# A change to a kernel

A Trainium2 kernel in raw Bass. Each change is traced through the code before it is run; then its result is given, and at the end why.

## The inputs

From the reference program:

~~~python
D_MODEL = 1024
BATCH = 1
SEQ = 256
DEPTH = 2
CHUNK = 64
N_META = 16
D_MIX = D_MODEL
D_POOL = D_MIX // 4
D_CONV = D_MIX // 4
D_RET = D_MIX - D_POOL - D_CONV
POOL_WINDOWS = (2, 4, 8, 16)
N_POOL_GROUPS = len(POOL_WINDOWS)
POOL_GROUP = D_POOL // N_POOL_GROUPS
CONV_WIDTH = 31
RET_HEADS = 4
RET_HEAD_DIM = D_RET // RET_HEADS
ROPE_BASE = 10000.0
D_FF = ((8 * D_MODEL // 3 + 63) // 64) * 64
D_IN = D_POOL + 2 * D_CONV + 4 * D_RET
DEEPNORM_ALPHA = (2.0 * DEPTH) ** 0.25
DEEPNORM_BETA = (8.0 * DEPTH) ** -0.25
LN_EPS = 1e-5
GRID_W = 64
CTX_LEN = 256
EPS = 1e-6
NEG_INF = -1e30
NA_HEADS = 8
NA_HEAD_DIM = 64
NA_WIN_ROWS = 8
NA_WIN_COLS = 16
NA_WIDTH = NA_HEADS * NA_HEAD_DIM
ML_HEADS = 4
ML_HEAD_DIM = 128
ML_WIDTH = ML_HEADS * ML_HEAD_DIM
ML_CHUNK = 128
ML_CONV = 3
ML_GATES = 4 * ML_HEADS
EVEN_IN = 3 * NA_WIDTH + 4 * ML_WIDTH + ML_GATES
EVEN_OUT = NA_WIDTH + ML_WIDTH
MLA_HEADS = 16
MLA_NOPE = 64
MLA_ROPE = 32
MLA_V = 64
MLA_Q_RANK = 256
FFN_CONV = 3
def setup_inputs(seed=0):
    out = dict(first_inputs(seed))
    for name, value in second_inputs(seed + 1).items():
        if name != "x":
            out[name + "_2"] = value
    return out
def setup_inputs(seed=0):
    import zlib
    import numpy as np
    out = dict(_drawn_inputs(seed))
    spreads = {}
    factors = {'pool_scale': 5.704,
     'conv_db': 8.0,
     'conv_ln_g': 5.882,
     'conv_ln_b': 8.0,
     'ret_gn_g': 5.728,
     'ffn_conv_b_2': 4.321,
     'ev_conv_b_2': 8.0,
     'ev_rpb_2': 8.0,
     'od_q_norm_g_2': 8.0,
     'od_kv_norm_g_2': 3.17}
    for name, (base, spread) in spreads.items():
        noise = np.random.default_rng([zlib.crc32(name.encode()), seed]).standard_normal(out[name].shape)
        drawn = base * np.exp(spread * noise) if base else spread * noise
        out[name] = jnp.asarray(drawn.astype(out[name].dtype))
    for name, factor in factors.items():
        out[name] = (out[name] * factor).astype(out[name].dtype)
    return out
~~~

## The kernel

This version passes the check below. Parts that the changes do not touch are left out, as marked.

~~~python
import math
from contextlib import ExitStack
import numpy as np
import concourse.bass as bass
from concourse import mybir
ALU = mybir.AluOpType
ACT = mybir.ActivationFunctionType
AX = mybir.AxisListType
F32 = mybir.dt.float32
F32R = mybir.dt.float32r
P = 128
D = 1024
CT = D // P
META = 16
SEQ = 256
CTX = 256
L1 = META + SEQ
# ... lines 18 to 25 left out
RH = 4
# ... lines 27 to 37 left out
POOL_STEPS = 9
# ... lines 39 to 55 left out
V_LNG, V_LNB, V_PS, V_DW, V_DB, V_CG, V_CB, V_GN = 0, 24, 48, 50, 112, 114, 116, 118
NV = 122
def build(nc, A, out):
    with ExitStack() as ctx:
        def sem(name):
            return ctx.enter_context(nc.semaphore(name))
# ... lines 62 to 78 left out
        VEC = small.put("VEC", [NV])
# ... lines 80 to 84 left out
        MOD = MODF[:, :, :].rearrange("p (l m) g -> p l m g", l=DEPTH)
# ... lines 86 to 89 left out
        EPS5 = small.put("EPS5", [1])
# ... lines 91 to 93 left out
        X = place("X", "X", 0, [CT, L2])
        XL = X[:, :, X0:L2]
        norm = Row("N")
        PL = norm.put("PL", [CT, L1])
        XHI1 = norm.put("XHI1", [CT, L1], F32R)
        SLF = place("N", "SLF", CT * L1, [CT, L1])
        XLO1 = norm.put("XLO1", [CT, L1], F32R)
        SUM1 = norm.put("SUM1", [2, L1])
        MH = norm.put("MH", [L1])
# ... lines 103 to 106 left out
        T1 = place("N", "T1", 0, [2, L1])
        T2 = place("N", "T2", 2 * L1, [2, L1])
# ... lines 109 to 114 left out
        QK = mixg.put("QK", [8, L1])
        SLM = place("G", "SLM", 0, [CT, L1])
        V1 = mixg.put("V1", [3, 512])
        OT = mixg.put("OT", [RH, L1])
        GS = mixg.put("GS", [RH, L1])
        ST = mixg.put("ST", [2, 3, L1])
        OSQ = mixg.put("OSQ", [RH, L1])
        GSTD = mixg.put("GSTD", [L1])
        CSG = mixg.put("CSG", [2, L1])
        CY = mixg.put("CY", [2, L1])
        ACC = mixg.put("ACC", [2, L1])
# ... lines 126 to 130 left out
        IC = mixb.put("IC", [2, L1])
        PW = mixb.put("PW", [2, P])
        PWC = mixb.put("PWC", [4, P])
        XP = mixb.put("XP", [2, 16 + L1])
        YPH = place("B", "YPH", mixb.at, [2, L1], F32R)
        YPL = place("B", "YPL", mixb.at + 2 * L1, [2, L1], F32R)
        PT_ = [mixb.put(f"PT{n}", [2, 16 + L1]) for n in range(4)]
        WN = mixb.put("WN", [2, L1])
        PM = mixb.put("PM", [2, L1])
        CSTD = mixb.put("CSTD", [L1])
# ... lines 141 to 205 left out
        PS = ctx.enter_context(nc.psum_tensor("PS", [P, 8, 512], F32))
# ... lines 207 to 221 left out
        def item(qk, keys, scale, v, rows, o, bias=None):
            return {"qk": qk, "keys": keys, "scale": scale, "v": v, "rows": rows, "out": o, "bias": bias}
        def na_item(h, t):
            q = slice(64 * (h % 2), 64 * (h % 2) + 64)
            keys = CTX if t < 2 else L2
            c = slice(P * (t % 2), P * (t % 2) + P)
# ... lines 228 to 231 left out
        def mla_item(h, t):
            q = slice(64 * (h % 2), 64 * (h % 2) + 64)
            c = slice(t * P, (t + 1) * P)
# ... lines 235 to 249 left out
        def tokens(q):
            return slice(META if q >= 4 else 0, L1)
# ... lines 252 to 260 left out
        w1_high, w1_split, unit1_done, tile_out = sem("w1_high"), sem("w1_split"), sem("unit1_done"), sem("tile_out")
# ... lines 262 to 264 left out
        in_mean, in_centred, in_squared, in_var = sem("in_mean"), sem("in_centred"), sem("in_squared"), sem("in_var")
        half_added, half_mean, half_copied, x_shifted = (sem("half_added"), sem("half_mean"), sem("half_copied"),
                                                         sem("x_shifted"))
        tile_taken, tile_squared, sum_added, square_added = (sem("tile_taken"), sem("tile_squared"), sem("sum_added1"),
                                                             sem("square_added"))
        ln_mean, ln_power, ln_dsq, ln_var = sem("ln_mean"), sem("ln_power"), sem("ln_dsq"), sem("ln_var")
# ... lines 271 to 278 stand in the diff
        xp_copied, pool_step, pooled = sem("xp_copied"), sem("pool_step"), sem("pooled")
        y_high, y_low, gs_done = sem("y_high"), sem("y_low"), sem("gs_done")
        cv_mean, cv_centred, cv_squared, cv_var, cv_std, cv_rstd, cv_normed, cv_silu, pw_done = (
            sem("cv_mean"), sem("cv_centred"), sem("cv_squared"), sem("cv_var"), sem("cv_std"), sem("cv_rstd"),
            sem("cv_normed"), sem("cv_silu"), sem("pw_done"))
        gn_var, gn_std, gn_rstd, gn_spread, gn_z, gn_y = (sem("gn_var"), sem("gn_std"), sem("gn_rstd"),
# ... lines 285 to 347 left out
        earlier = [max((m for m in range(n) if slot_of[m] == slot_of[n]), default=None) for n in range(UNITS)]
# ... lines 349 to 365 left out
        class Steps:
            def __init__(self, eng, s, base=0, total=None):
                self.eng, self.s, self.base, self.n, self.total = eng, s, base, 0, total
            def did(self, ins):
                self.n += 1
                ins.then_inc(self.s, 1)
                return ins
            def wait(self, back=0):
                self.eng.wait_ge(self.s, self.base + (self.n - back))
            def link(self, ins):
                self.did(ins)
                self.wait()
            def end(self):
                assert self.total is None or self.n == self.total, (self.n, self.total)
        def mm(pe, o, w, x, first, last):
            return pe.matmul(o, w, x, start=first, stop=last)
        def bc(t, n):
            return t.rearrange("p (o n) -> p o n", o=1).to_broadcast([P, n, t.shape[-1]])
        block = ctx.enter_context(nc.Block())
        @block.sync
        def _(sp):
            def load_unit(n, src):
# ... lines 388 to 391 left out
                sp.dma_start(RAW[:, slot_of[n], 0:w], src[:, 0:w]).then_inc(w1_loaded[slot_of[n]], 16)
# ... lines 393 to 419 left out
        def _(pool):
# ... lines 421 to 435 left out
            pool.memset(EPS5[:, :], 1e-5).then_inc(start_set, 1)
# ... lines 437 to 439 left out
            def add_halves(q):
                pool.wait_ge(ln_out, 8 * q + 8)
                tk = tokens(q)
                pool.tensor_tensor(SUM1[:, :, tk], XL[:, 0:2, tk], XL[:, 2:4, tk], ALU.add).then_inc(half_added, 1)
                for c in (2, 3):
                    pool.wait_ge(half_added, 3 * q + c - 1)
                    pool.tensor_tensor(SUM1[:, :, tk], SUM1[:, :, tk], XL[:, 2 * c:2 * c + 2, tk], ALU.add)\
                        .then_inc(half_added, 1)
            def shift_x(q):
                pool.wait_ge(half_copied, q + 1)
                tk = tokens(q)
                for c in range(4):
                    pool.tensor_tensor(PL[:, 2 * c:2 * c + 2, tk], XL[:, 2 * c:2 * c + 2, tk], bc(MH[:, tk], 2),
                                       ALU.subtract).then_inc(x_shifted, 1)
            def add_tiles(q):
                tk = tokens(q)
                s = SUM1[:, 0, tk]
                for j in range(1, 7):
# ... lines 458 to 460 left out
                    pool.tensor_tensor(s, PL[:, 0, tk] if j == 1 else s, PL[:, j, tk], ALU.add).then_inc(sum_added, 1)
            def ffn(l, b):
                i, q = 2 * l + b, 3 * l + 2 * b
                add_halves(q)
                for step in range(FFN_STEPS):
# ... lines 466 to 468 left out
                    if step == 6:
                        shift_x(q)
                        if i == 3:
                            pool.wait_ge(x_shifted, 4 * 6)
# ... lines 473 to 478 left out
            def mixer(l):
                q, base = 3 * l + 1, POOL_STEPS * l
                pool.wait_ge(ada_done, 6 * (2 * l + 1))
                for dst, src in ((RC[:, :], A["rope_c"]), (RS[:, :, :], A["rope_s"]), (DT[:, :, :, :], A["decay"]),
                                 (IC[:, :, :], A["inv_count"]), (PW[:, :, :], A["pool_w"][l, :, :, :]),
                                 (PWC[:, :, :], A["conv_pw"][l, :, :, :])):
                    pool.dma_start(dst, src).then_inc(tab1_loaded, 16)
                pool.wait_ge(tile_out, 8 * q)
                pool.memset(CP[:, :, 0:TAPS - 1], 0.0).then_inc(pads_set, 1)
# ... lines 488 to 513 stand in the diff
                        pool.wait_ge(tile_out, 8 * q + 8)
                    ada_load(12 * (2 * l + 1) + h)
            for l in range(DEPTH):
                ffn(l, 0)
                mixer(l)
                ffn(l, 1)
# ... lines 520 to 545 left out
            for odd in range(2):
                pool.wait_ge(pool2_step, QUERY_SET - 2 + odd)
                q = slice(64 * odd, 64 * odd + 64)
# ... lines 549 to 552 left out
            for n in range(2):
                pool.dma_start(BIASES[n][:, :, :, :, :], A["bias"][:, 4 * n:4 * n + 4, :, :, :]).then_inc(tab_loaded, 16)
# ... lines 555 to 575 left out
        def _(pe):
# ... lines 577 to 588 left out
            def two_units_first(n, e):
                tk = tokens(e) if e == 5 else slice(0, L1)
                for z in range(2):
                    pe.wait_ge(w1_split, n + z + 1)
# ... lines 593 to 606 left out
            def unit_tile(n, j, bank, hi, lo, tk=slice(0, L1)):
                for k in range(CT):
                    last = three(PS[:, bank, tk], n, j * CT + k, hi[:, k, tk], lo[:, k, tk], k == 0, k == CT - 1)
                return last
            def unit(n, bank, hi, lo, tk=slice(0, L1)):
                pe.wait_ge(w1_split, n + 1)
# ... lines 613 to 650 left out
            def ffn1(l, b):
# ... lines 652 to 655 left out
                for f in range(2, FT):
                    if f >= 3:
                        pe.wait_ge(gated, FT * i + f - 2)
                    unit(u0 + f, 2 * (f % 3), XHI1, XLO1, tk).then_inc(unit1_done, 1)
# ... lines 660 to 664 left out
                for d in range(DN_EARLY):
                    pe.wait_ge(w1_split, u0 + FT + d + 1)
                    pe.wait_ge(g_low, FT * i + 2 * d + 2)
                    for kk in range(2):
                        k = 2 * d + kk
                        for j in (6, 2, 3, 4, 5, 7, 0, 1):
                            if k == 0 and j == 6:
                                pe.wait_ge(half_copied, q + 1)
# ... lines 673 to 683 left out
                pe.wait_ge(w1_split, u0 + FFN_STEPS)
# ... lines 685 to 698 left out
            def mixer(l):
# ... lines 700 to 702 left out
                unit(u0 + 2, 4, XHI1, XLO1).then_inc(unit1_done, 1)
                pe.wait_ge(conv_in, l + 1)
                unit(u0 + 3, 0, XHI1, XLO1).then_inc(unit1_done, 1)
                mean_half(q)
                unit(u0 + 4, 2, XHI1, XLO1).then_inc(unit1_done, 1)
                pe.wait_ge(rotated, 4 * l + 1)
                unit(u0 + 5, 4, XHI1, XLO1).then_inc(unit1_done, 1)
                def token_major(n, bank):
                    pe.wait_ge(w1_split, n + 1)
                    for t, (c0, w) in enumerate(((0, P), (P, P), (2 * P, META))):
                        o = PS[0:w, bank + t // 2, 256 * (t % 2):256 * (t % 2) + 256]
                        for k in range(CT):
                            wh, wl = (t_[:, n % SLOTS, k * 256:(k + 1) * 256] for t_ in (WHI1, WLO1))
                            xh, xl = (t_[:, k, c0:c0 + w] for t_ in (XHI1, XLO1))
                            mm(pe, o, xh, wh, k == 0, False)
                            mm(pe, o, xh, wl, False, False)
# ... lines 719 to 735 stand in the diff
                    pe.wait_ge(v_centred, 2 * l + h // 2 + 1)
                    if h == 0:
                        pe.wait_ge(ada_taken, 4 * (2 * l + 1))
# ... lines 739 to 747 stand in the diff
                scores(0)
# ... lines 749 to 786 stand in the diff
                        last = mm(pe, PS[:, j, 0:L1], PWC[:, 2 * j + k, :], CY[:, k, :], k == 0, k == 1)
                last.then_inc(pw_done, 1)
                tk = tokens(q)
                def mixed(k):
                    return (YPH[:, k, tk], YPL[:, k, tk]) if k < 2 else (XHI1[:, k, tk], XLO1[:, k, tk])
                def out_blocks(k, tiles):
                    pe.wait_ge(y_low, 8 * l + k + 1)
                    hi, lo = mixed(k)
                    for j in tiles:
                        n = u0 + MIX_OUT0 + j // 2
                        last = three(PS[:, j, tk], n, (j % 2) * CT + k, hi, lo, k == 0,
# ... lines 798 to 800 left out
                for z in range(2):
                    pe.wait_ge(w1_split, u0 + MIX_OUT0 + z + 1)
                pe.wait_ge(gs_done, 2 * l + 2)
                out_blocks(0, (2, 3))
                out_blocks(1, (2, 3))
                pe.wait_ge(y_low, 8 * l + 4)
# ... lines 807 to 816 left out
                for z in range(2, 4):
                    pe.wait_ge(gn_y, 4 * l + 2 * z - 2)
                    pe.wait_ge(w1_split, u0 + MIX_OUT0 + z + 1)
                    for j in range(2):
                        for k in range(CT):
                            hi, lo = mixed(k)
                            last = three(PS[:, 2 * z + j, tk], u0 + MIX_OUT0 + z, j * CT + k, hi, lo, k == 0,
# ... lines 824 to 831 left out
            def split(n):
                pe.wait_ge(w1_split, highs[n])
# ... lines 834 to 962 left out
            def mlstm():
# ... lines 964 to 982 left out
                def values(n):
                    h, t = n // 4, n % 4
                    pe.wait_ge(ml_copied, n + 1)
                    if t == 0 and h >= 1:
                        pe.wait_ge(ml_out, h)
                    for j in range(ML_KEYS[t]):
                        last = mm(pe, PS[:, 7, t * P:(t + 1) * P], VM[:, j, h * P:(h + 1) * P], PTT[n % 2][:, j, :],
                                  j == 0, j == ML_KEYS[t] - 1)
                    last.then_inc(ml_pv, 1)
# ... lines 992 to 1029 left out
            def attend(items, base, probs, turned, banks, between=lambda n: None):
                def scores(n):
                    it = items[n]
                    if n >= len(banks):
                        pe.wait_ge(at_max, base + n - len(banks) + 1)
                        pe.wait_ge(at_exp, base + n - len(banks) + 1)
                    a, b = it["qk"]
                    o = PS[:, banks[n % len(banks)], :]
                    last = mm(pe, o[:, 0:it["keys"]], a, b, True, it["bias"] is None)
                    if it["bias"] is not None:
                        pe.wait_ge(tab_loaded, BIAS_LOADED)
                        last = mm(pe, o[:, CTX:L2], IDN8[:, :], it["bias"], False, True)
                    last.then_inc(at_scores, 1)
# ... lines 1043 to 1050 left out
                def values(n):
                    it = items[n]
                    pe.wait_ge(at_copied, base + n + 1)
                    if base + n >= 2:
                        pe.wait_ge(at_out, base + n - 1)
                    nk = it["keys"] // P
                    for j in range(nk):
                        last = mm(pe, PS[:, 6 + n % 2, 0:P], it["v"](j), turned[n % 2][:, j, :], j == 0, j == nk - 1)
                    last.then_inc(at_pv, 1)
# ... lines 1060 to 1085 left out
            def ffn_both():
# ... lines 1087 to 1097 left out
                def block_k(d, kk, tiles):
                    n, k = FFN0 + FT + d, 2 * d + kk
                    hi, lo = hidden(k)
# ... lines 1101 to 1204 left out
            def ffn_latent():
# ... lines 1206 to 1226 left out
                for d in range(DN_EARLY):
                    split(FFN1 + FT + d)
                    pe.wait_ge(hid_low, FT + 2 * d + 2)
                    for part in ((0, 1, 2, 3, 4, 5), (6,), (7,)) if d == 0 else (range(CT),):
                        if d == 0:
                            pe.wait_ge(conv_taken, conv_at(1, part[-1] + 14))
                        for kk in range(2):
                            k = 2 * d + kk
                            hi, lo = hidden(k, 1)
# ... lines 1236 to 1241 left out
                for j in range(CT):
                    for d in range(DN_EARLY, DN_UNITS):
                        for kk in range(2):
                            hi, lo = hidden(2 * d + kk, 1)
# ... lines 1246 to 1260 left out
        def _(act):
            act.wait_ge(x_loaded, 16 * N_X)
            act.activation(SC[:, :, :], SC[:, :, :], ACT.Silu).then_inc(silu_c, 1)
            def high(n):
                if n >= UNITS:
                    return
                s = slot_of[n]
                act.wait_ge(w1_loaded[s], 16 * loads[n])
                if earlier[n] is not None:
                    r, value = released[earlier[n]]
                    act.wait_ge(r, value)
                w = width(n)
                act.copy(WHI1[:, s, 0:w], RAW[:, s, 0:w]).then_inc(w1_high, 1)
            def norm_out(e, gain, bias):
                tk = tokens(e - 1)
                for k in range(CT):
# ... lines 1277 to 1281 left out
                    act.activation(XL[:, k, tk] if e < 6 else X[:, k, CTX:L2],
                                   PL[:, k, tk], ACT.Identity, scale=gain(k),
                                   bias=bias(k)).then_inc(ln_out, 1)
            def input_norm():
# ... lines 1286 to 1290 left out
                act.activation(RSTD[:, 0:L1], PS[:, 5, 0:L1], ACT.Sqrt, bias=EPS5[:, 0:1]).then_inc(ln_std, 1)
                norm_out(0, lambda k: LNIN[:, 0, k:k + 1], lambda k: LNIN[:, 1, k:k + 1])
            def square_tiles(q, sl, tiles):
                tk = tokens(q)
                for j in tiles:
                    act.wait_ge(tile_taken, 8 * q + j + 1)
                    act.activation(sl[:, j, tk], PL[:, j, tk], ACT.Square).then_inc(tile_squared, 1)
            def norm(q):
# ... lines 1299 to 1302 left out
                act.activation(DSQ[:, tk], PS[:, 5, tk], ACT.Square).then_inc(ln_dsq, 1)
                act.wait_ge(ln_var, q + 1)
                act.activation(RSTD[:, tk], VAR[:, tk], ACT.Sqrt, bias=EPSH[:, 0:1]).then_inc(ln_std, 1)
# ... lines 1306 to 1308 left out
            def copy_half(q):
                tk = tokens(q)
                act.wait_ge(half_mean, q + 1)
                act.copy(MH[:, tk], PS[:, 6, tk]).then_inc(half_copied, 1)
            def ffn1(l, b):
                i, q = 2 * l + b, 3 * l + 2 * b
                u0 = unit_of(l, 2 * b, 0)
                tk = tokens(q) if b else slice(0, L1)
# ... lines 1317 to 1323 left out
                def gate_high(f):
                    act.wait_ge(gated, FT * i + f + 1)
                    r = rows_of(f)
                    act.copy(GHI[r, f, tk], SG[r, f % 2, tk]).then_inc(g_high, 1)
# ... lines 1328 to 1340 left out
                for step in range(FT + 1, FFN_STEPS - 2):
                    high(u0 + step + 2)
                    if i == 3 and step == FT + 4:
                        act.wait_ge(ctx_loaded, 16)
                        act.wait_ge(*released[u0 + FT - 1])
                        for c in range(4):
                            act.activation(SQC[:, 2 * c:2 * c + 2, :], X[:, 2 * c:2 * c + 2, 0:CTX], ACT.Square)\
# ... lines 1348 to 1353 left out
            def mixer(l):
# ... lines 1355 to 1359 left out
                def copy_values(z):
                    done(6 + z)
                    for t in range(3):
                        w = P if t < 2 else META
                        for h in range(2):
                            c = 256 * (t % 2) + P * h
                            last = act.activation(V1[0:w, t, 256 * z + P * h:256 * z + P * h + P],
# ... lines 1367 to 1372 stand in the diff
                    act.activation(OSQ[:, h, :], PS[:, 7, 0:L1], ACT.Square).then_inc(ret_squared, 1)
                high(u0 + 2)
                high(u0 + 3)
                done(1)
                act.activation(CSG[:, :, :], PS[:, 2:4, 0:L1], ACT.Sigmoid).then_inc(conv_gate, 1)
# ... lines 1378 to 1410 stand in the diff
                                   bias=VEC[:, V_CB + t:V_CB + t + 1]).then_inc(cv_silu, 1)
                done(10)
                act.activation(GS[:, 2:4, :], PS[:, 2:4, 0:L1], ACT.Silu).then_inc(gs_done, 1)
                act.wait_ge(gn_var, l + 1)
                act.activation(GSTD[:, :], PS[:, 4, 0:L1], ACT.Sqrt, bias=EPS5[:, 0:1]).then_inc(gn_std, 1)
                act.wait_ge(pw_done, l + 1)
                for t in range(2):
                    act.copy(XHI1[:, 2 + t, :], PS[:, t, 0:L1]).then_inc(y_high, 1)
                for h in range(RH):
                    act.wait_ge(gn_y, 4 * l + h + 1)
                    act.copy(XHI1[:, 4 + h, :], GS[:, h, :]).then_inc(y_high, 1)
# ... lines 1422 to 1437 left out
            def in_square(e, z):
                for c in range(4):
# ... lines 1440 to 1443 left out
                    act.activation(SQ[:, 2 * c:2 * c + 2, HALF[z]], X[:, 2 * c:2 * c + 2, HALF[z]], ACT.Square)\
                        .then_inc(in_sq[z], 1)
            def in_root(e, z, bank):
                act.wait_ge(norm_power[z], in_at(e))
                act.activation(rst(z), PS[:, bank, 0:SEQ], ACT.Sqrt, bias=EPS6[:, 0:1]).then_inc(norm_std[z], 1)
            def in_hi(e, z):
                for k in range(CT):
                    act.wait_ge(in_scaled[z], CT * e + k + 1)
                    act.activation(XB[:, z, 0, k, :], PRE[:, k, HALF[z]], ACT.Identity,
                                   bias=MOD[:, e // 2, 24 * (e % 2) + k, z:z + 1]).then_inc(in_high[z], 1)
            def y_square(m, z, u, src):
                act.wait_ge(y_done[z], 4 * m + u + 1)
                act.activation(SQ[:, 2 * u:2 * u + 2, HALF[z]], src, ACT.Square).then_inc(y_squared[z], 1)
            def y_square_both(m, u):
                act.wait_ge(y_done[1], 4 * m + u + 1)
                act.activation(SQ[:, 2 * u:2 * u + 2, :], PS[:, 2 * u:2 * u + 2, :], ACT.Square)                    .then_inc(y_squared[1], 1)
            def y_root(m, z, bank):
                act.wait_ge(norm_power[z], y_at(m))
                act.activation(rst(z), PS[:, bank, 0:SEQ], ACT.Sqrt, bias=EPS6[:, 0:1]).then_inc(norm_std[z], 1)
# ... lines 1463 to 1466 left out
            def taps(c, n, banks, vec):
                act.wait_ge(*released[n])
                if c >= 2:
                    act.wait_ge(conv_free, c - 1)
                cb, ac = CB[c % 2], AC[c % 2]
                for a in range(2):
                    act.copy(cb[:, a, :, 1:257], two(PS[:, banks + a, :]))
                for a in range(2):
                    last = act.activation(ac[:, a, :, :], two(PS[:, banks + a, :]), ACT.Identity, scale=vec(a, 1),
                                          bias=vec(a, 3))
                last.then_inc(conv_taken, 1)
# ... lines 1478 to 1501 left out
            def hidden_high(i, k):
                act.wait_ge(conv_free, 4 + FT * i + k + 1)
                base = (FFN0, FFN1)[i]
                if k >= 3:
                    act.wait_ge(*released[base + (FT - 1 if k < 3 + CT else FT + (k - CT) // 2)])
                if i == 0:
                    act.copy(hidden(k)[0], two(G[:, k, :])).then_inc(hid_high, 1)
                else:
                    act.copy(hidden(k, 1)[0], G[:, k, HALF[1]]).then_inc(hid_high, 1)
            def even_inputs():
# ... lines 1512 to 1520 left out
                act.copy(WGH[:, :, :], WG[:, :, :]).then_inc(gate_act, 1)
# ... lines 1522 to 1543 left out
                act.activation(GE[:, :, :], GE[:, :, :], ACT.Ln, bias=1.0).then_inc(gate_act, 1)
# ... lines 1545 to 1550 left out
            def mlstm():
# ... lines 1552 to 1563 left out
                def na_take(i):
                    act.wait_ge(na_done, i + 1)
                    src = PS[:, i % 2, :]
# ... lines 1567 to 1761 left out
        def _(v):
            v.memset(MODF[:, :, :], 0.0).then_inc(start_set, 1)
            def rest(n):
                if n >= UNITS:
                    return
                s = slot_of[n]
                v.wait_ge(w1_high, highs[n])
                w = width(n)
                v.tensor_tensor(WLO1[:, s, 0:w], RAW[:, s, 0:w], WHI1[:, s, 0:w].bitcast(F32), ALU.subtract)\
                    .then_inc(w1_split, 1)
# ... lines 1772 to 1783 left out
            def ada_ops(i, step):
                for n in range(96 * i + ADA_FROM[step], 96 * i + ADA_FROM[step + 1]):
# ... lines 1786 to 1793 left out
                    else:
                        v.wait_ge(ada_step, n - 1)
                        v.scalar_tensor_tensor(a, w, c, a, ALU.mult, ALU.add).then_inc(ada_step, 1)
            def ada_take(b, count, done):
                v.wait_ge(ada_done, done)
                v.tensor_tensor(MODF[:, 4 * b:4 * b + 4 * count, :],
                                PS[:, 7, 0:8 * count].rearrange("p (a b) -> p a b", b=2),
                                ADAB[:, 4 * b:4 * b + 4 * count].rearrange("p (a o) -> p a o", o=1)
                                .to_broadcast([P, 4 * count, 2]), ALU.add).then_inc(ada_taken, 1)
            def pair(c, tk):
                return PL[:, 2 * c:2 * c + 2, tk]
            def scale_pair(e, c):
                tk = tokens(e - 1)
                v.tensor_tensor(pair(c, tk), pair(c, tk), bc(RSTD[:, tk], 2), ALU.mult).then_inc(ln_scaled, 1)
# ... lines 1808 to 1812 left out
            def invert(e):
                v.wait_ge(ln_std, e + 1)
                tk = tokens(e - 1)
                v.reciprocal(RSTD[:, tk], RSTD[:, tk]).then_inc(ln_rstd, 1)
                v.wait_ge(ln_rstd, e + 1)
            def input_norm():
                v.wait_ge(in_mean, 1)
                for c in range(4):
                    v.tensor_tensor(pair(c, slice(0, L1)), pair(c, slice(0, L1)), bc(PS[:, 4, 0:L1], 2), ALU.subtract).then_inc(in_centred, 1)
# ... lines 1822 to 1827 left out
            def take_tiles(q, c, sl, first, second):
                tk = tokens(q)
                s = SUM1[:, 1, tk]
                def take(j):
                    if j == 0:
                        v.wait_ge(x_shifted, 4 * q + 4)
# ... lines 1834 to 1836 left out
                def add(j):
# ... lines 1838 to 1840 left out
                    v.tensor_tensor(s, sl[:, 0, tk] if j == 1 else s, sl[:, j, tk], ALU.add).then_inc(square_added, 1)
# ... lines 1842 to 1857 left out
            def norm(q):
                e = q + 1
                tk = tokens(q)
                def centre(c):
                    v.tensor_tensor(pair(c, tk), pair(c, tk), bc(PS[:, 5, tk], 2), ALU.subtract).then_inc(ln_centred, 1)
# ... lines 1863 to 1867 left out
                v.tensor_tensor(VAR[:, tk], PS[:, 6, tk], DSQ[:, tk], ALU.subtract).then_inc(ln_var, 1)
# ... lines 1869 to 1923 left out
            def mixer(l):
                q = 3 * l + 1
                u0 = unit_of(l, 1, 0)
                rot = Steps(v, rot_step, 8 * l, 8)
# ... lines 1928 to 1930 left out
                def taps(a, b):
                    for t in range(a, b):
                        for j in range(2):
                            w = VEC[:, V_DW + 2 * t + j:V_DW + 2 * t + j + 1]
                            if t == 0:
                                ins = v.tensor_scalar(ACC[:, j, :], CP[:, j, 0:L1], w,
                                                      VEC[:, V_DB + j:V_DB + j + 1], ALU.mult, ALU.add)
                            else:
                                v.wait_ge(conv_tap, l * 62 + (2 * t + j - 1))
                                ins = v.scalar_tensor_tensor(ACC[:, j, :], CP[:, j, t:t + L1], w, ACC[:, j, :],
                                                             ALU.mult, ALU.add)
                            ins.then_inc(conv_tap, 1)
                def rotate(n):
                    done(2 + n)
                    bank = (4, 0, 2, 4)[n]
                    if n:
                        v.wait_ge(rotated, 4 * l + n)
                    v.tensor_tensor(T1[:, :, :], PS[:, bank:bank + 2, 0:L1], bc(RC[:, :], 2), ALU.mult)
# ... lines 1949 to 1955 stand in the diff
                        v.wait_ge(ret_out, 4 * l + h - 1)
                    v.tensor_tensor(ST[:, h % 2, 0:2, :], PS[:, 4:6, 0:L1], DT[:, h, 0:2, :], ALU.mult)
                    v.tensor_tensor(ST[0:META, h % 2, 2, :], PS[0:META, 6, 0:L1], DT[0:META, h, 2, :], ALU.mult)\
                        .then_inc(ret_decayed, 1)
                def centre_values(z):
                    v.wait_ge(v_copied, 2 * l + z + 1)
                    v.tensor_scalar(VS[:, z, 0:2, :], VS[:, z, 0:2, :], -1.0 / P, None, ALU.mult)
                    v.tensor_scalar(VS[0:META, z, 2, :], VS[0:META, z, 2, :], -1.0 / P, None, ALU.mult)\
                        .then_inc(v_mean, 1)
                    v.wait_ge(v_mean, 2 * l + z + 1)
                    for t in range(3):
                        w = P if t < 2 else META
                        o = V1[0:w, t, 256 * z:256 * z + 256].rearrange("p (h c) -> p h c", h=2)
# ... lines 1969 to 1974 stand in the diff
                    v.scalar_tensor_tensor(GS[:, h, :], OT[:, h, :], VEC[:, V_GN + h:V_GN + h + 1], GS[:, h, :],
                                           ALU.mult, ALU.mult).then_inc(gn_z, 1)
# ... lines 1977 to 2029 stand in the diff
                v.reciprocal(GSTD[:, :], GSTD[:, :]).then_inc(gn_rstd, 1)
                for t in range(2):
# ... lines 2032 to 2037 stand in the diff
                        v.wait_ge(gn_z, 4 * l + h + 1)
                        v.tensor_tensor(GS[:, h, :], GS[:, h, :], PS[:, 4 + h, 0:L1], ALU.mult).then_inc(gn_y, 1)
                    if h >= 1:
                        v.wait_ge(y_high, 8 * l + 4 + h)
                        v.tensor_tensor(XLO1[:, 3 + h, :], GS[:, h - 1, :], XHI1[:, 3 + h, :].bitcast(F32),
                                        ALU.subtract).then_inc(y_low, 1)
# ... lines 2044 to 2056 left out
            vs = Steps(v, vec_step)
            def rst(z):
                return RSC[:, :] if z == 0 else RSTD[:, CTX:L2]
            def in_recip(e, z):
                v.wait_ge(norm_std[z], in_at(e))
                vs.did(v.reciprocal(rst(z), rst(z)))
            def in_tiles(e, z):
                l, w = e // 2, e % 2
                v.wait_ge(gains_step, 10 * (l + 1))
                vs.wait()
                if e:
                    v.wait_ge(x_ready[z], 4 * e)
                for k in range(CT + 2):
# ... lines 2070 to 2072 left out
                    if k >= 2:
                        j = k - 2
                        v.wait_ge(in_high[z], CT * e + j + 1)
                        v.scalar_tensor_tensor(XB[:, z, 1, j, :], PRE[:, j, HALF[z]], MOD[:, l, 24 * w + j, z:z + 1],
                                               XB[:, z, 0, j, :].bitcast(F32), ALU.add, ALU.subtract)\
                            .then_inc(in_low[z], 1)
            def y_take(m, z, u, src):
                l, w = m // 2, m % 2
                v.wait_ge(y_squared[1 if m == 1 else z], 4 * m + u + 1)
                for a in range(2):
                    last = v.tensor_scalar(PRE[:, 2 * u + a, HALF[z]], src[:, a, :], GOUT[:, l, w, 2 * u + a, z:z + 1],
# ... lines 2084 to 2090 left out
            def post(m, z):
                v.wait_ge(norm_std[z], y_at(m))
                vs.link(v.reciprocal(rst(z), rst(z)))
                for c in range(5):
# ... lines 2095 to 2097 left out
                    if c:
                        q = (slice(0, P), slice(2 * c - 2, 2 * c), HALF[z])
                        vs.wait(1 if c < 4 else 0)
                        v.tensor_tensor(X[q], X[q], PRE[q], ALU.add).then_inc(x_ready[z], 1)
# ... lines 2102 to 2105 left out
            def side(c, vec, z=None):
# ... lines 2107 to 2114 left out
                vs.wait(1)
                vs.did(tap(1, 2))
                vs.wait(1)
# ... lines 2118 to 2131 left out
            def hidden_low(i, k):
                v.wait_ge(hid_high, FT * i + k + 1)
                if i == 0:
                    hi, lo = hidden(k)
                    v.tensor_tensor(lo, two(G[:, k, :]), hi.bitcast(F32), ALU.subtract).then_inc(hid_low, 1)
                else:
                    hi, lo = hidden(k, 1)
                    v.tensor_tensor(lo, G[:, k, HALF[1]], hi.bitcast(F32), ALU.subtract).then_inc(hid_low, 1)
            def even_inputs():
# ... lines 2141 to 2151 left out
                v.tensor_tensor(WGL[:, :, :], WG[:, :, :], WGH[:, :, :].bitcast(F32), ALU.subtract).then_inc(gate_step, 1)
# ... lines 2153 to 2164 left out
                v.tensor_tensor(GT[:, :, :], PS[:, 4, 0:64].rearrange("p (a b) -> p a b", a=4), bc(GBIAS[:, :], 4),
                                ALU.add).then_inc(gate_step, 1)
# ... lines 2167 to 2173 left out
                v.tensor_tensor(LS[:, :, :], LS[:, :, :], GE[:, :, :], ALU.subtract).then_inc(gate_step, 1)
# ... lines 2175 to 2177 left out
                v.tensor_tensor(GR[0:4, :, :], FR[0:4, :, :], PS[0:4, 4:6, :], ALU.add).then_inc(gate_step, 1)
# ... lines 2179 to 2182 left out
            def mlstm():
                def args(n):
# ... lines 2185 to 2187 left out
                    vs.wait()
# ... lines 2189 to 2250 left out
            def attend(items, base, probs, banks, between):
                def top(n):
# ... lines 2253 to 2255 left out
                    src = PS[:, banks[n % len(banks)], 0:w]
# ... lines 2257 to 2419 left out
def shape_tables():
# ... lines 2421 to 2427 left out
    decay = np.zeros((P, RH, 3, L1))
# ... lines 2429 to 2462 left out
def lay_out(i):
# ... lines 2464 to 2504 left out
    def taps(w, b, lead):
        t = columns(cat([w, b[None]], 0)).transpose(0, 2, 1)
        return t if lead is None else t.reshape(P, 2, -1, 4).transpose(0, 2, 1, 3)
# ... lines 2508 to 2542 left out
~~~

## The check

Each version is built for the chip and then run in the instruction-level simulator with its race detector on. The run must end, and the outputs must be finite and agree with the reference within bounds. A version can fail by a data race, a semaphore race, a deadlock, NaN or inf, wrong values, a read of memory that it has not written, or a refusal by the build. The simulator fills memory that was never written with NaN and refuses most reads of bytes that still belong to an earlier tile.

## Change 1, to the kernel above

~~~diff
--- before.py
+++ after.py
@@ -271,8 +271,8 @@
         ln_centred, ln_std, ln_rstd, ln_scaled = sem("ln_centred"), sem("ln_std"), sem("ln_rstd"), sem("ln_scaled")
         x1_high, ln_out, x1_split = sem("x1_high"), sem("ln_out"), sem("x1_split")
         tab1_loaded, pads_set = sem("tab1_loaded"), sem("pads_set")
-        conv_gate, conv_in, conv_tap, rot_step, rotated = (sem("conv_gate"), sem("conv_in"), sem("conv_tap"),
-                                                           sem("rot_step"), sem("rotated"))
+        conv_gate, conv_in, conv_tap, rot_step, rot_sum, rotated = (sem("conv_gate"), sem("conv_in"), sem("conv_tap"),
+                                                           sem("rot_step"), sem("rot_sum"), sem("rotated"))
         v_copied, v_mean, v_centred = sem("v_copied"), sem("v_mean"), sem("v_centred")
         ret_scores, ret_decayed, ret_out, ret_squared = (sem("ret_scores"), sem("ret_decayed"), sem("ret_out"),
                                                          sem("ret_squared"))
@@ -488,26 +488,9 @@
                 pool.memset(XP[:, :, 0:16], 0.0).then_inc(pads_set, 1)
                 for t in PT_:
                     pool.memset(t[:, :, 0:16], 0.0).then_inc(pads_set, 1)
+                pool.memset(V1[:, 2, :], 0.0).then_inc(pads_set, 1)
+                pool.memset(ST[:, :, 2, :], 0.0).then_inc(pads_set, 1)
                 add_halves(q)
-                pool.wait_ge(rotated, 4 * l + 4)
-                shift_x(q)
-                pool.wait_ge(xp_copied, l + 1)
-                pool.wait_ge(pads_set, 6 * (l + 1))
-                pool.wait_ge(tab1_loaded, 16 * 6 * (l + 1))
-                st = Steps(pool, pool_step, base, POOL_STEPS)
-                src, n = XP, 16 + L1
-                for j in range(4):
-                    w = 1 << j
-                    lo = 2 * w - 1
-                    st.link(pool.tensor_tensor(PT_[j][:, :, lo:n], src[:, :, lo:n], src[:, :, lo - w:n - w], ALU.add))
-                    src = PT_[j]
-                for j in range(4):
-                    q64 = slice(64 * (j % 2), 64 * (j % 2) + 64)
-                    st.did(pool.tensor_tensor(WN[q64, j // 2, :], PT_[j][q64, j // 2, 16:n], IC[q64, j // 2, :],
-                                              ALU.mult))
-                st.wait()
-                st.did(pool.tensor_tensor(PM[:, :, :], WN[:, :, :], XP[:, :, 16:n], ALU.subtract))
-                st.end()
                 add_tiles(q)
                 for h in range(ADA_RING):
                     if h == 2:
@@ -719,17 +702,15 @@
                             last = mm(pe, o, xl, wh, False, k == CT - 1)
                     last.then_inc(unit1_done, 1)
                 def scores(h):
+                    pe.wait_ge(rotated, 4 * l + 3 + h // 2)
                     if h == 0:
-                        pe.wait_ge(rotated, 4 * l + 4)
+                        pe.wait_ge(rot_step, 8 * l + 8)
                         pe.wait_ge(half_copied, q + 1)
                     else:
                         pe.wait_ge(ret_decayed, 4 * l + h)
-                    q64 = slice(64 * (h % 2), 64 * (h % 2) + 64)
                     for jt in range(3):
                         w = P if jt < 2 else META
-                        for a in range(2):
-                            last = mm(pe, PS[0:w, 4 + jt, 0:L1], QK[q64, 4 + 2 * (h // 2) + a, jt * P:jt * P + w],
-                                      QK[q64, 2 * (h // 2) + a, :], a == 0, a == 1)
+                        last = mm(pe, PS[0:w, 4 + jt, 0:L1], QK[:, 4 + h, jt * P:jt * P + w], QK[:, h, :], True, True)
                     last.then_inc(ret_scores, 1)
                 def values(h):
                     pe.wait_ge(ret_decayed, 4 * l + h + 1)
@@ -739,9 +720,8 @@
                     else:
                         pe.wait_ge(ret_squared, 4 * l + h)
                     for jt in range(3):
-                        w = P if jt < 2 else META
-                        last = mm(pe, PS[:, 7, 0:L1], V1[0:w, jt, h * P:(h + 1) * P], ST[0:w, h % 2, jt, :],
-                                  jt == 0, jt == 2)
+                        last = mm(pe, PS[:, 7, 0:L1], V1[:, jt, h * P:(h + 1) * P], ST[:, h % 2, jt, :], jt == 0,
+                                  jt == 2)
                     last.then_inc(ret_out, 1)
                 pe.wait_ge(rotated, 4 * l + 2)
                 token_major(u0 + 6, 0)
@@ -749,38 +729,40 @@
                 pe.wait_ge(rotated, 4 * l + 3)
                 token_major(u0 + 7, 2)
                 scores(1)
+                values(0)
                 pe.wait_ge(v_copied, 2 * l + 1)
                 unit(u0 + 8, 0, XHI1, XLO1).then_inc(unit1_done, 1)
-                values(0)
                 scores(2)
                 values(1)
                 pe.wait_ge(v_copied, 2 * l + 2)
                 unit(u0 + 9, 2, XHI1, XLO1).then_inc(unit1_done, 1)
-                pe.wait_ge(pool_step, POOL_STEPS * (l + 1))
+                pe.wait_ge(conv_tap, 62 * (l + 1))
                 pe.wait_ge(xp_copied, l + 1)
-                for t in range(2):
-                    last = mm(pe, PS[:, t, 0:L1], PW[:, t, :], PM[:, t, :], True, True)
-                last.then_inc(pooled, 1)
-                scores(3)
-                values(2)
-                pe.wait_ge(conv_tap, 62 * (l + 1))
-                pe.wait_ge(y_low, 8 * l + 2)
                 for t in range(2):
                     last = mm(pe, PS[:, 0, 0:L1], ONES[:, 1, :], ACC[:, t, :], t == 0, t == 1)
                 last.then_inc(cv_mean, 1)
-                pe.wait_ge(w1_split, u0 + 11)
-                pe.wait_ge(gs_done, 2 * l + 1)
-                unit_tile(u0 + 10, 0, 2, XHI1, XLO1)
+                scores(3)
+                values(2)
                 pe.wait_ge(cv_squared, l + 1)
                 for t in range(2):
                     last = mm(pe, PS[:, 1, 0:L1], ONES[:, 1, :], CSG[:, t, :], t == 0, t == 1)
                 last.then_inc(cv_var, 1)
+                pe.wait_ge(w1_split, u0 + 11)
+                pe.wait_ge(gs_done, 2 * l + 1)
+                unit_tile(u0 + 10, 0, 2, XHI1, XLO1)
                 values(3)
+                pe.wait_ge(pool_step, POOL_STEPS * (l + 1))
+                pe.wait_ge(cv_centred, l + 1)
+                pe.wait_ge(cv_std, l + 1)
+                for t in range(2):
+                    last = mm(pe, PS[:, t, 0:L1], PW[:, t, :], PM[:, t, :], True, True)
+                last.then_inc(pooled, 1)
                 unit_tile(u0 + 10, 1, 3, XHI1, XLO1).then_inc(unit1_done, 1)
                 pe.wait_ge(ret_squared, 4 * l + 4)
                 for h in range(RH):
                     last = mm(pe, PS[32 * h:32 * h + 32, 4, 0:L1], ONES[:, 2, 0:32], OSQ[:, h, :], True, True)
                 last.then_inc(gn_var, 1)
+                pe.wait_ge(y_low, 8 * l + 2)
                 pe.wait_ge(cv_silu, 2 * l + 2)
                 for j in range(2):
                     for k in range(2):
@@ -1367,6 +1349,12 @@
                                                   PS[0:w, 2 * z + t // 2, c:c + P], ACT.Identity,
                                                   accum_out=VS[0:w, z, t, h:h + 1])
                     last.then_inc(v_copied, 1)
+                def place_rotated(n):
+                    act.wait_ge(rot_sum, 4 * l + n + 1)
+                    for h in range(2):
+                        for a in range(2):
+                            last = act.copy(QK[64 * a:64 * a + 64, 2 * n + h, :], T1[64 * h:64 * h + 64, a, :])
+                    last.then_inc(rotated, 1)
                 def copy_head(h):
                     act.wait_ge(ret_out, 4 * l + h + 1)
                     act.copy(OT[:, h, :], PS[:, 7, 0:L1])
@@ -1378,33 +1366,37 @@
                 high(u0 + 4)
                 high(u0 + 5)
                 high(u0 + 6)
+                place_rotated(0)
                 copy_half(q)
                 high(u0 + 7)
+                place_rotated(1)
                 high(u0 + 8)
+                place_rotated(2)
                 high(u0 + 9)
+                place_rotated(3)
+                act.wait_ge(pads_set, 8 * (l + 1))
                 copy_values(0)
                 high(u0 + 10)
                 copy_values(1)
+                copy_head(0)
                 high(u0 + 11)
                 done(8)
-                act.wait_ge(pads_set, 6 * (l + 1))
                 act.copy(XP[:, :, 16:16 + L1], PS[:, 0:2, 0:L1]).then_inc(xp_copied, 1)
-                copy_head(0)
+                copy_head(1)
                 high(u0 + 12)
-                copy_head(1)
                 done(9)
                 act.activation(GS[:, 0:2, :], PS[:, 2:4, 0:L1], ACT.Silu).then_inc(gs_done, 1)
+                act.wait_ge(cv_centred, l + 1)
+                act.activation(CSG[:, :, :], ACC[:, :, :], ACT.Square).then_inc(cv_squared, 1)
+                copy_head(2)
+                act.wait_ge(cv_var, l + 1)
+                act.activation(CSTD[:, :], PS[:, 1, 0:L1], ACT.Sqrt, bias=EPS5[:, 0:1]).then_inc(cv_std, 1)
+                high(u0 + 13)
+                copy_head(3)
                 act.wait_ge(pooled, l + 1)
                 for t in range(2):
                     act.activation(YPH[:, t, :], PS[:, t, 0:L1], ACT.Identity, scale=VEC[:, V_PS + t:V_PS + t + 1])\
                         .then_inc(y_high, 1)
-                high(u0 + 13)
-                copy_head(2)
-                act.wait_ge(cv_centred, l + 1)
-                act.activation(CSG[:, :, :], ACC[:, :, :], ACT.Square).then_inc(cv_squared, 1)
-                act.wait_ge(cv_var, l + 1)
-                act.activation(CSTD[:, :], PS[:, 1, 0:L1], ACT.Sqrt, bias=EPS5[:, 0:1]).then_inc(cv_std, 1)
-                copy_head(3)
                 act.wait_ge(cv_normed, l + 1)
                 for t in range(2):
                     act.activation(CY[:, t, :], ACC[:, t, :], ACT.Silu, scale=VEC[:, V_CG + t:V_CG + t + 1],
@@ -1949,7 +1941,7 @@
                     rot.did(v.tensor_tensor(T2[:, 0, :], PS[:, bank + 1, 0:L1], RS[:, 0, :], ALU.mult))
                     rot.did(v.tensor_tensor(T2[:, 1, :], PS[:, bank, 0:L1], RS[:, 1, :], ALU.mult))
                     rot.wait()
-                    v.tensor_tensor(QK[:, 2 * n:2 * n + 2, :], T1[:, :, :], T2[:, :, :], ALU.add).then_inc(rotated, 1)
+                    v.tensor_tensor(T1[:, :, :], T1[:, :, :], T2[:, :, :], ALU.add).then_inc(rot_sum, 1)
                 def decay(h):
                     v.wait_ge(ret_scores, 4 * l + h + 1)
                     if h >= 2:
@@ -1969,6 +1961,30 @@
                         m = VS[0:w, z, t, :].rearrange("p (h o) -> p h o", o=1).to_broadcast([w, 2, P])
                         last = v.tensor_tensor(o, o, m, ALU.add)
                     last.then_inc(v_centred, 1)
+                def shift(c):
+                    tk = tokens(q)
+                    v.wait_ge(half_copied, q + 1)
+                    v.wait_ge(rotated, 4 * l + 4)
+                    v.tensor_tensor(pair(c, tk), XL[:, 2 * c:2 * c + 2, tk], bc(MH[:, tk], 2), ALU.subtract)\
+                        .then_inc(x_shifted, 1)
+                def pool_windows():
+                    v.wait_ge(xp_copied, l + 1)
+                    v.wait_ge(pads_set, 8 * (l + 1))
+                    v.wait_ge(tab1_loaded, 16 * 6 * (l + 1))
+                    st = Steps(v, pool_step, POOL_STEPS * l, POOL_STEPS)
+                    src, n = XP, 16 + L1
+                    for j in range(4):
+                        w = 1 << j
+                        lo = 2 * w - 1
+                        st.link(v.tensor_tensor(PT_[j][:, :, lo:n], src[:, :, lo:n], src[:, :, lo - w:n - w], ALU.add))
+                        src = PT_[j]
+                    for j in range(4):
+                        q64 = slice(64 * (j % 2), 64 * (j % 2) + 64)
+                        st.did(v.tensor_tensor(WN[q64, j // 2, :], PT_[j][q64, j // 2, 16:n], IC[q64, j // 2, :],
+                                               ALU.mult))
+                    st.wait()
+                    st.did(v.tensor_tensor(PM[:, :, :], WN[:, :, :], XP[:, :, 16:n], ALU.subtract))
+                    st.end()
                 def head_gain(h):
                     v.wait_ge(ret_squared, 4 * l + h + 1)
                     v.wait_ge(gs_done, 2 * l + h // 2 + 1)
@@ -1977,53 +1993,56 @@
                 rest(u0 + 2)
                 rest(u0 + 3)
                 v.wait_ge(conv_gate, l + 1)
-                v.wait_ge(pads_set, 6 * (l + 1))
+                v.wait_ge(pads_set, 8 * (l + 1))
                 v.tensor_tensor(CP[:, :, TAPS - 1:TAPS - 1 + L1], PS[:, 0:2, 0:L1], CSG[:, :, :], ALU.mult)\
                     .then_inc(conv_in, 1)
+                v.wait_ge(conv_in, l + 1)
+                taps(0, 4)
                 rest(u0 + 4)
-                v.wait_ge(conv_in, l + 1)
-                taps(0, 2)
                 v.wait_ge(tab1_loaded, 16 * 6 * (l + 1))
                 rotate(0)
                 rest(u0 + 5)
-                taps(2, 4)
+                taps(4, 6)
                 rotate(1)
                 rest(u0 + 6)
-                taps(4, 5)
+                taps(6, 7)
                 rotate(2)
                 rest(u0 + 7)
-                taps(5, 7)
+                taps(7, 9)
                 rotate(3)
-                rest(u0 + 8)
-                rest(u0 + 9)
-                taps(7, 14)
+                taps(9, 16)
                 decay(0)
                 centre_values(0)
-                taps(14, 21)
-                rest(u0 + 10)
+                rest(u0 + 8)
+                taps(16, 24)
+                decay(1)
                 centre_values(1)
-                decay(1)
-                rest(u0 + 11)
-                taps(21, 28)
+                rest(u0 + 9)
+                taps(24, 28)
+                pool_windows()
                 decay(2)
                 taps(28, 31)
+                rest(u0 + 10)
+                v.wait_ge(cv_mean, l + 1)
+                v.wait_ge(conv_tap, 62 * (l + 1))
+                v.tensor_tensor(ACC[:, :, :], ACC[:, :, :], bc(PS[:, 0, 0:L1], 2), ALU.subtract).then_inc(cv_centred, 1)
+                decay(3)
+                rest(u0 + 11)
+                v.wait_ge(cv_std, l + 1)
+                v.reciprocal(CSTD[:, :], CSTD[:, :]).then_inc(cv_rstd, 1)
+                v.wait_ge(cv_rstd, l + 1)
+                v.wait_ge(cv_squared, l + 1)
+                v.tensor_tensor(ACC[:, :, :], ACC[:, :, :], bc(CSTD[:, :], 2), ALU.mult).then_inc(cv_normed, 1)
                 rest(u0 + 12)
                 for t in range(2):
                     v.wait_ge(y_high, 8 * l + t + 1)
                     v.scalar_tensor_tensor(YPL[:, t, :], PS[:, t, 0:L1], VEC[:, V_PS + t:V_PS + t + 1],
                                            YPH[:, t, :].bitcast(F32), ALU.mult, ALU.subtract).then_inc(y_low, 1)
-                decay(3)
-                v.wait_ge(cv_mean, l + 1)
-                v.wait_ge(conv_tap, 62 * (l + 1))
-                v.tensor_tensor(ACC[:, :, :], ACC[:, :, :], bc(PS[:, 0, 0:L1], 2), ALU.subtract).then_inc(cv_centred, 1)
                 head_gain(0)
                 head_gain(1)
                 rest(u0 + 13)
-                v.wait_ge(cv_std, l + 1)
-                v.reciprocal(CSTD[:, :], CSTD[:, :]).then_inc(cv_rstd, 1)
-                v.wait_ge(cv_rstd, l + 1)
-                v.wait_ge(cv_squared, l + 1)
-                v.tensor_tensor(ACC[:, :, :], ACC[:, :, :], bc(CSTD[:, :], 2), ALU.mult).then_inc(cv_normed, 1)
+                shift(0)
+                shift(1)
                 head_gain(2)
                 head_gain(3)
                 v.wait_ge(gn_std, l + 1)
@@ -2032,6 +2051,8 @@
                     v.wait_ge(y_high, 8 * l + 3 + t)
                     v.tensor_tensor(XLO1[:, 2 + t, :], PS[:, t, 0:L1], XHI1[:, 2 + t, :].bitcast(F32), ALU.subtract)\
                         .then_inc(y_low, 1)
+                shift(2)
+                shift(3)
                 for h in range(RH + 1):
                     if h < RH:
                         v.wait_ge(gn_spread, 4 * l + h + 1)
~~~

### Trace

1. Hunks in order.
- Semaphores: `rot_sum` is added.
- Pool mixer: memsets of `V1[:, 2, :]` and `ST[:, :, 2, :]` on `pads_set`; `shift_x(q)` and the nine window steps leave this queue.
- PE `scores`/`values`: one full-height matmul per key tile, banks 4 to 6; 128-row `V1`/`ST` into bank 7.
- PE order: `values(0)`, conv mean, conv variance, pooled matmul and `y_low` wait move.
- ACT: `place_rotated` copies `T1` into `QK` and raises `rotated`; the sequence is reordered.
- DVE: rotation sums into `T1`; `shift` and `pool_windows` arrive; taps, decays and rests are reordered.

2. Counts. `pads_set` per layer was CP, XP and four `PT_`, which is 6; two more give 8, and all three waits now read `8 * (l + 1)`. `rot_step` has two `rot.did` per rotation, 8 per layer, matching `8 * l + 8`. `pool_step` has 4 + 4 + 1 = 9 = POOL_STEPS, base 9l. Taps run 0-4, 4-6, 6-7, 7-9, 9-16, 16-24, 24-28, 28-31: all 31 taps, 62 increments. `x_shifted` gets four per block from `shift(0..3)`. All agree.

3. Layout of `QK`. Before, half a of pair head h lay in partitions 64h, slot 2n+a. Now `QK[64 * a:64 * a + 64, 2 * n + h, :]` takes `T1[64 * h:64 * h + 64, a, :]`. n = 0,1 fill query slots 0 to 3; n = 2,3 fill key slots 4 to 7. `QK[:, 4 + h, ...]` with `QK[:, h, :]` contracts both halves of head h in one 128-row product, the sum of the two former products. For h = 0 the keys come from n = 2, so 4l+3 is right; for h = 2, 4l+4 is right. The copy starts at partitions 0 or 64 with 64 rows, each operand's partitions coming from dim 0 alone. The Trainium skill does not say that ACT's input and output must share a start partition.

4. Does a rotation overwrite `T1` while ACT reads it? `rotate(n)` waits `rotated` 4l+n for n > 0, raised by the last of ACT's four copies. T2 is safe too, because the sum that reads it raises `rot_sum`, which ACT awaits first. The in-place sum is elementwise and follows `rot.wait()`, as its predecessor did.

5. PSUM bank 4 at `scores(0)`. `rotated` 4l+3 does not cover rotation 3, which reads banks 4 and 5. The added `rot_step` 8l+8 does: both T2 products carry it, and the T1 product precedes them on DVE's strict FIFO. Bank 6 is covered by `half_copied`. Banks 0 and 2 for `token_major` wait `rotated` 2 and 3, later than the reads.

6. Zero rows. Could rows 16 to 127 of the third tile be NaN? Pool zeroes them. ACT waits `pads_set` 8 before `copy_values(0)`, and DVE before `conv_in`, thus before `decay`; both then write only rows 0 to 15. `values` reads after `ret_decayed` and `v_centred`, so the zeros are ordered before PE. At l = 1 FFN data may have occupied the row, but the memset is repeated. Pool issues it after `tile_out` 8q, when PE has finished the preceding FFN, and after `ada_done`. The buffers that share row G during the FFN are left out, so that boundary cannot be fully checked here.

7. ACT against DVE and PE for a cycle. `place_rotated(0)` needs `rest(u0+4)`, taps 0 to 3 and unit 2; ACT has issued highs through u0+6. `place_rotated(1)` needs `rest(u0+5)` and `rotated` 1. Rotation 2 needs `rest(u0+6)` and rotation 3 `rest(u0+7)`, both after their highs. `copy_half` needs `mean_half`, which PE reaches after `conv_in` and unit u0+3, without later ACT work. The slot count is left out, but the old order called `high(u0+13)` before `copy_head(2)`, on which `values(3)` and then unit u0+10's end depended; a working old kernel therefore could not need u0+10 there. The new placement is later.

8. Second half of the cycle check. `decay(0)` needs only `scores(0)`. `centre_values(0)` needs `copy_values(0)`, then `values(0)` frees `copy_head(0)`. `scores(2)` needs `decay(1)`; `values(1)` needs `copy_head(0)`. Unit u0+9 needs `centre_values(1)` then `rest(u0+9)`, both reachable. XP is copied after unit u0+8, so `pool_windows` proceeds. `decay(2)` needs `scores(2)` and `ret_out` 1. After tap 31 and `rest(u0+10)`, DVE waits `cv_mean`; PE gets there once u0+9 is done. `cv_centred` frees ACT's square; PE's `scores(3)` needs `decay(2)`, and `values(2)` needs `copy_head(1)`, issued before the square. `decay(3)` then follows `scores(3)`. `values(3)` needs `copy_head(2)`, which precedes ACT's `cv_var` wait. No cycle.

9. Banks 0 and 1. The conv mean in bank 0 follows `xp_copied`. The variance in bank 1 follows `cv_squared`. The pooled matmuls wait `cv_centred` (bank 0 read) and `cv_std` (bank 1 read). Pointwise results wait `y_low` 8l+2, which follows ACT's YPH reads through `y_high` and DVE's own. Banks 2 and 3 for u0+10 wait `gs_done`. Bank 4 for `gn_var` follows `values(3)`, hence `decay(3)`. All close.

10. Does YPH overwrite live `PT_`? ACT waits `pooled`, PE waits the ninth pool step, and step nine itself waits for the four WN products that read `PT_`. Closed. Pool's pad writes at l = 1 come after the preceding FFN's `tile_out`, hence after layer 0's DVE reads.

11. `shift` on DVE. PL shares bytes with T1 and T2; `rotated` 4l+4 puts ACT's last T1 read first. MH follows `half_copied`. `take(0)` waits `x_shifted` 4q+4, met by DVE's four earlier instructions, so no self-deadlock. Does mixing Pool and DVE increments race? Pool's earlier four are seen by DVE's `take` in the earlier block, and its next follow `half_copied` of the next block. Pool's `add_tiles` lost its `half_copied` ordering on SUM1; its wait lines are left out, but the first sum needs taken tiles, which follow all four shifts.

12. CSTD and ACC: the reciprocal waits `cv_std`, the product waits `cv_rstd` and `cv_squared`, and silu waits `cv_normed`. XHI1 tiles 2 to 7 are overwritten only after ACT's `done(10)`. New DVE operands begin in matching quadrants, so the skill's hang condition for two SBUF inputs is not met.

13. No fault follows from the printed lines. The riskiest new access is Pool's early memset of ST and V1, closed by `tile_out` 8q before it and `pads_set` 8 after it; the PL shift is closed by `rotated` 4l+4. The residue is the unseen G-row sharing. The forecast is a pass.

Verdict before the run: it passes the check (chance of passing: 82 in 100).

### Result

The version passed the check. It also gave the right result on a Trainium2 chip.

## Why change 1 passed

A near version failed with a data race:

~~~text
PsumBankConflict: PSUM bank conflict (core 0): PE WRITE(PS) and the earlier DVE READ(PS) both use PSUM bank 4, partitions 0-31, and nothing orders them: the earlier instruction is DVE instruction #269 and engine PE is only synchronized with DVE instructions through #261.
Prior Instruction I-20172 : DVE TensorTensor out=[dt.float32@T2_77_set+272:[[544, 128], [1, 272]]] in=[dt.float32@PS_set+2048:[[4096, 128], [1, 272]], dt.float32@RS_97_set+272:[[544, 128], [1, 272]]] op=AluOpType.mult  update:S[rot_step]++1
[cut]
~~~

From that version to this one:

~~~diff
--- before.py
+++ after.py
@@ -705,4 +705,5 @@
                     pe.wait_ge(rotated, 4 * l + 3 + h // 2)
                     if h == 0:
+                        pe.wait_ge(rot_step, 8 * l + 8)
                         pe.wait_ge(half_copied, q + 1)
                     else:
~~~

The most fragile place is PSUM bank 4 at `scores(0)`. The change moves the increment of `rotated` from DVE's sum to ACT's `place_rotated`, and head 0's wait becomes `4 * l + 3 + h // 2`, that is 4l+3, because heads 0 and 1 need only rotations 0 and 2. But `rotate(3)` reads banks 4 and 5 (`bank = (4, 0, 2, 4)[n]`), and `scores(0)` writes `PS[0:w, 4 + jt, 0:L1]`. Before the change `pe.wait_ge(rotated, 4 * l + 4)` put rotation 3 entirely before that write.

The line that replaces it is `pe.wait_ge(rot_step, 8 * l + 8)`: each rotation makes two `rot.did` increments, so 8 means that both T2 products of rotation 3 have finished. The T1 product, which reads the same banks without a `rot.did`, is issued earlier on DVE's in-order queue.

The near version lacks only this line. Its message names a PE write and a DVE read of bank 4: a multiply by `RS` at offset 272, which is `RS[:, 1, :]`, into `T2[:, 1, :]`, carrying `rot_step`. That is the last bank read of a rotation, and the rotation is number 3, because `rotated` 4l+3 already orders rotation 0, the only other one that reads bank 4. The PSUM page states the rule: two engines on one bank and quadrant must be ordered.

The trace in hindsight. Step 5 decided it: it found that 4l+3 leaves rotation 3 reading banks 4 and 5, and that `rot_step` 8l+8 closes this. Step 11 is right that PL shares bytes with T1 and T2, though only in part: T1 and T2 cover 0 to 4 × L1 of row N, which is PL's first half only, so only `shift(0)` and `shift(1)` overlap them; the wait is right all the same. Steps 6 and 11 rested on left-out lines (the G-row sharing and `add_tiles`' wait), and step 7 argued from the slot order of the old code; the pass settles these for the simulator, and the correct chip result agrees. Step 3's doubt about ACT moving data between partition halves is settled by both runs.

To carry over. When a change weakens a semaphore wait because the consumer needs less data, check whether the old value also protected a PSUM bank that the consumer overwrites, and find the wait that now orders the last read of that bank.
